# Differential-attention scores: high and low key halves stacked on the contraction axis, with duplicated high query halves and a reordered score product

A Trainium2 kernel in raw Bass, reviewed for correctness before it was run.

## The reference

~~~python
import math
import jax, jax.numpy as jnp
from jax import lax
import numpy as np
D_MODEL = 2048
BATCH = 1
SEQ = 128
DEPTH = 1
DEC_BATCH = 1
DEC_SEQ = 512
PAST_LEN = 256
GRID_W = 64
Q_BLOCK = 128
ROPE_THETA = 10000.0
EPS = 1e-6
H_A = 8
DK_A = 64
DV_A = 2 * DK_A
H_B = 8
KV_B = 2
DH_B = 128
G_B = H_B // KV_B
A_Q = H_A * 2 * DK_A
A_K = H_A * 2 * DK_A
A_V = H_A * DV_A
A_G = H_A * DV_A
B_Q = H_B * DH_B
B_K = KV_B * DH_B
B_V = KV_B * DH_B
B_G = H_B * DH_B
D_IN = A_Q + A_K + A_V + A_G + B_Q + B_K + B_V + B_G
D_MIX = A_V + B_Q
SPLIT_POINTS = [int(s) for s in np.cumsum([A_Q, A_K, A_V, A_G, B_Q, B_K, B_V])]
kernel_name = "hymba_diff_gqa_diffusion_step"
def rms_norm(x, g):
    xf = x.astype(jnp.float32)
    y = xf * lax.rsqrt(jnp.mean(xf * xf, axis=-1, keepdims=True) + EPS)
    return (y * g.astype(jnp.float32)).astype(x.dtype)
def adaln(cond, w_ada_l, b_ada_l):
    mod = jax.nn.silu(cond) @ w_ada_l + b_ada_l
    return jnp.split(mod, 3, axis=-1)
def axial_rope(n_tok, rot_dim):
    n_rows = n_tok // GRID_W
    rows = jnp.repeat(jnp.arange(n_rows, dtype=jnp.float32), GRID_W)
    cols = jnp.tile(jnp.arange(GRID_W, dtype=jnp.float32), n_rows)
    quarter = rot_dim // 4
    inv_freq = 1.0 / (ROPE_THETA ** (jnp.arange(quarter, dtype=jnp.float32) / quarter))
    ang = jnp.concatenate([rows[:, None] * inv_freq, cols[:, None] * inv_freq], axis=-1)
    return jnp.cos(ang), jnp.sin(ang)
def apply_rope(x, cos, sin):
    shape = (1, cos.shape[0]) + (1,) * (x.ndim - 3) + (cos.shape[1],)
    cos = cos.reshape(shape)
    sin = sin.reshape(shape)
    xf = x.astype(jnp.float32)
    x1, x2 = jnp.split(xf, 2, axis=-1)
    out = jnp.concatenate([x1 * cos - x2 * sin, x1 * sin + x2 * cos], axis=-1)
    return out.astype(x.dtype)
def sweep_query_blocks(attend, q):
    b, lq = q.shape[:2]
    nb = lq // Q_BLOCK
    qb = jnp.moveaxis(q.reshape((b, nb, Q_BLOCK) + q.shape[2:]), 1, 0)
    out = lax.map(attend, qb)
    out = jnp.moveaxis(out, 0, 1)
    return out.reshape((b, lq) + out.shape[3:])
def diff_attention(q, k, v, lam):
    scale = 1.0 / math.sqrt(DK_A)
    def attend(qb):
        s = jnp.einsum('bqhcd,bshcd->bhcqs', qb, k).astype(jnp.float32) * scale
        p = jax.nn.softmax(s, axis=-1)
        p = p[:, :, 0] - lam[None, :, None, None] * p[:, :, 1]
        return jnp.einsum('bhqs,bshe->bqhe', p.astype(v.dtype), v)
    return sweep_query_blocks(attend, q)
def gqa_attention(q, k, v):
    b, lq = q.shape[:2]
    q = q.reshape(b, lq, KV_B, G_B, DH_B)
    scale = 1.0 / math.sqrt(DH_B)
    def attend(qb):
        s = jnp.einsum('bqkgd,bskd->bkgqs', qb, k).astype(jnp.float32) * scale
        p = jax.nn.softmax(s, axis=-1)
        return jnp.einsum('bkgqs,bskd->bqkgd', p.astype(v.dtype), v)
    out = sweep_query_blocks(attend, q)
    return out.reshape(b, lq, H_B, DH_B)
def mixer_inputs(h, w_in_l, q_norm_l, k_norm_l):
    b, n = h.shape[:2]
    z = h @ w_in_l
    qa, ka, va, ga, qb, kb, vb, gb = jnp.split(z, SPLIT_POINTS, axis=-1)
    qa = qa.reshape(b, n, H_A, 2, DK_A)
    ka = ka.reshape(b, n, H_A, 2, DK_A)
    va = va.reshape(b, n, H_A, DV_A)
    qb = rms_norm(qb.reshape(b, n, H_B, DH_B), q_norm_l)
    kb = rms_norm(kb.reshape(b, n, KV_B, DH_B), k_norm_l)
    vb = vb.reshape(b, n, KV_B, DH_B)
    return qa, ka, va, ga, qb, kb, vb, gb
def mixer_outputs(oa, ob, ga, gb, subln_l, lam_init, w_out_l):
    b, n = oa.shape[:2]
    oa = rms_norm(oa, subln_l) * (1.0 - lam_init)
    o = jnp.concatenate([oa.reshape(b, n, A_V) * jax.nn.silu(ga),
                         ob.reshape(b, n, B_Q) * jax.nn.silu(gb)], axis=-1)
    return o @ w_out_l
def diff_lambda(lq1, lk1, lq2, lk2, lam_init):
    f = jnp.float32
    return (jnp.exp(jnp.sum(lq1.astype(f) * lk1.astype(f), axis=-1))
            - jnp.exp(jnp.sum(lq2.astype(f) * lk2.astype(f), axis=-1)) + lam_init)
def setup_inputs(seed: int = 0) -> dict:
    key = jax.random.key(seed)
    ks = jax.random.split(key, 24)
    f = jnp.float32
    nrm = lambda k, s: jax.random.normal(k, s, f)
    d = D_MODEL
    return {
        "x_prompt": nrm(ks[0], (BATCH, SEQ, d)),
        "x_sample": nrm(ks[1], (DEC_BATCH, DEC_SEQ, d)),
        "cache_diff_k": nrm(ks[2], (DEC_BATCH, DEPTH, PAST_LEN, H_A, 2 * DK_A)),
        "cache_diff_v": nrm(ks[3], (DEC_BATCH, DEPTH, PAST_LEN, H_A, DV_A)),
        "cache_gqa_k": nrm(ks[4], (DEC_BATCH, DEPTH, PAST_LEN, KV_B, DH_B)),
        "cache_gqa_v": nrm(ks[5], (DEC_BATCH, DEPTH, PAST_LEN, KV_B, DH_B)),
        "c": nrm(ks[6], (DEC_BATCH, d)),
        "c_ctx": nrm(ks[7], (d,)),
        "w_ada": nrm(ks[8], (DEPTH, d, 3 * d)) * (0.5 * d ** -0.5),
        "b_ada": nrm(ks[9], (DEPTH, 3 * d)) * 0.02,
        "g_norm": 1.0 + 0.05 * nrm(ks[10], (DEPTH, d)),
        "w_in": nrm(ks[11], (DEPTH, d, D_IN)) * d ** -0.5,
        "lam_q1": nrm(ks[12], (DEPTH, H_A, DK_A)) * 0.1,
        "lam_k1": nrm(ks[13], (DEPTH, H_A, DK_A)) * 0.1,
        "lam_q2": nrm(ks[14], (DEPTH, H_A, DK_A)) * 0.1,
        "lam_k2": nrm(ks[15], (DEPTH, H_A, DK_A)) * 0.1,
        "subln_g": 1.0 + 0.05 * nrm(ks[16], (DEPTH, DV_A)),
        "q_norm_g": 1.0 + 0.05 * nrm(ks[17], (DEPTH, DH_B)),
        "k_norm_g": 1.0 + 0.05 * nrm(ks[18], (DEPTH, DH_B)),
        "w_out": nrm(ks[19], (DEPTH, D_MIX, d)) * D_MIX ** -0.5,
        "g_final": 1.0 + 0.05 * nrm(ks[20], (d,)),
    }
def reference(x_prompt, x_sample, cache_diff_k, cache_diff_v, cache_gqa_k, cache_gqa_v,
              c, c_ctx, w_ada, b_ada, g_norm, w_in, lam_q1, lam_k1, lam_q2, lam_k2,
              subln_g, q_norm_g, k_norm_g, w_out, g_final):
    xp = x_prompt
    xs = x_sample
    bp, n_ctx = xp.shape[:2]
    bs, n_lat = xs.shape[:2]
    n_past = cache_diff_k.shape[2]
    cos_a, sin_a = axial_rope(n_lat, DK_A)
    cos_b, sin_b = axial_rope(n_lat, DH_B)
    st_dk, st_dv, st_gk, st_gv = [], [], [], []
    for l in range(DEPTH):
        lam_init = 0.8 - 0.6 * math.exp(-0.3 * l)
        lam = diff_lambda(lam_q1[l], lam_k1[l], lam_q2[l], lam_k2[l], lam_init)
        shift, scale, gate = adaln(c_ctx[None, None, :], w_ada[l], b_ada[l])
        h = rms_norm(xp, g_norm[l]) * (1.0 + scale) + shift
        qa, ka, va, ga, qb, kb, vb, gb = mixer_inputs(h, w_in[l], q_norm_g[l], k_norm_g[l])
        oa = diff_attention(qa, ka, va, lam)
        ob = gqa_attention(qb, kb, vb)
        xp = xp + gate * mixer_outputs(oa, ob, ga, gb, subln_g[l], lam_init, w_out[l])
        st_dk.append(ka.reshape(bp, n_ctx, H_A, 2 * DK_A))
        st_dv.append(va)
        st_gk.append(kb)
        st_gv.append(vb)
        shift, scale, gate = adaln(c[:, None, :], w_ada[l], b_ada[l])
        h = rms_norm(xs, g_norm[l]) * (1.0 + scale) + shift
        qa, ka, va, ga, qb, kb, vb, gb = mixer_inputs(h, w_in[l], q_norm_g[l], k_norm_g[l])
        qa = apply_rope(qa, cos_a, sin_a)
        ka = apply_rope(ka, cos_a, sin_a)
        qb = apply_rope(qb, cos_b, sin_b)
        kb = apply_rope(kb, cos_b, sin_b)
        ka_all = jnp.concatenate([ka, cache_diff_k[:, l].reshape(bs, n_past, H_A, 2, DK_A)], axis=1)
        va_all = jnp.concatenate([va, cache_diff_v[:, l]], axis=1)
        kb_all = jnp.concatenate([kb, cache_gqa_k[:, l]], axis=1)
        vb_all = jnp.concatenate([vb, cache_gqa_v[:, l]], axis=1)
        oa = diff_attention(qa, ka_all, va_all, lam)
        ob = gqa_attention(qb, kb_all, vb_all)
        xs = xs + gate * mixer_outputs(oa, ob, ga, gb, subln_g[l], lam_init, w_out[l])
    y_prompt = rms_norm(xp, g_final)
    y_sample = rms_norm(xs, g_final)
    new_diff_k = jnp.stack(st_dk, axis=1)
    new_diff_v = jnp.stack(st_dv, axis=1)
    new_gqa_k = jnp.stack(st_gk, axis=1)
    new_gqa_v = jnp.stack(st_gv, axis=1)
    return (y_prompt, y_sample, new_diff_k, new_diff_v, new_gqa_k, new_gqa_v)
_drawn_inputs = setup_inputs
def setup_inputs(seed=0):
    import zlib
    import numpy as np
    out = dict(_drawn_inputs(seed))
    spreads = {}
    factors = {'cache_diff_k': 2.778,
     'cache_gqa_k': 8.0,
     'cache_gqa_v': 8.0,
     'lam_q1': 6.767,
     'lam_k1': 6.133,
     'lam_q2': 8.0,
     'lam_k2': 8.0,
     'subln_g': 8.0,
     'q_norm_g': 8.0}
    for name, (base, spread) in spreads.items():
        noise = np.random.default_rng([zlib.crc32(name.encode()), seed]).standard_normal(out[name].shape)
        drawn = base * np.exp(spread * noise) if base else spread * noise
        out[name] = __import__('jax').numpy.asarray(drawn.astype(out[name].dtype))
    for name, factor in factors.items():
        out[name] = (out[name] * factor).astype(out[name].dtype)
    return out
~~~

## The kernel before

This version passed the check below.

Parts that the change does not touch are left out, as marked.

~~~python
import math
from contextlib import ExitStack
import numpy as np
import concourse.bass as bass
from concourse import mybir
F32 = mybir.dt.float32
F32R = mybir.dt.float32r
ALU = mybir.AluOpType
ACT = mybir.ActivationFunctionType
AX_X = mybir.AxisListType.X
P = 128
D_MODEL = 2048
KT = D_MODEL // P
TILES = 5
LAT = 4
PAST = 2
NKEY = (LAT + PAST) * P
H_A, DK_A = 8, 64
H_B, KV_B, DH = 8, 2, 128
NCOL = 512
LAM_INIT = 0.8 - 0.6 * math.exp(0.0)
EPS = 1e-6
GRID_W = 64
A_COLS = 4 * H_A * DH
# ... lines 25 to 27 left out
KV_IT = 0
G_IT = 1
D_IT = G_IT + H_B // 2
OUT_IT = D_IT + H_A
OUTS = D_MODEL // NCOL
Y_LEFT = D_MODEL // 2
ITS = OUT_IT + OUTS
RING = 3
W_RING = 4
W_AHEAD = 3
RAW_RING = 2
ADA_RING = 6
GATE_EARLY = [9, 11, 13, 15]
GATE_LATE = [1, 2, 3, 4, 5, 7, 8, 9]
ADA_TILES = [2, 4, 4, 4, 2]
BLOCKS = len(ADA_TILES)
ADA_FIRST = [sum(ADA_TILES[:c]) for c in range(BLOCKS)]
ADA_LOADS = [2 * n for n in ADA_TILES]
ADA_LOAD0 = [sum(ADA_LOADS[:c]) for c in range(BLOCKS)]
HT_GROUPS = 4
FILL_ADA, FILL_COLS = [0, 0, 14, 0], 20
KV_QK_STEP = 13
SPLIT_K = 6
SEGMENTS = [(KV_IT, 0, 2), (G_IT, 0, 2), (KV_IT, 2, SPLIT_K), (G_IT, 2, SPLIT_K), (KV_IT, SPLIT_K, KT), (G_IT, SPLIT_K, KT)]
SEGMENTS += [(it, 0, KT) for it in range(G_IT + 1, ITS)]
PARTS = 4
COPIED, ADDED, LAST_ADDED = (0, 1), (2, 3), (4, 5)
ORDER = [(it, s) for it, k0, k1 in SEGMENTS for s in range(k0, k1)]
SEG_OF = [g for g, (it, k0, k1) in enumerate(SEGMENTS) for s in range(k0, k1)]
EARLY_PAIRS = (SPLIT_K + KT) // 2
# ... lines 58 to 65 left out
MIX = list(range(H_A, H_A + H_B)) + list(range(H_A))
ROW_LAG = 3
N_SPILL = KT - 2
STEPS = {
# ... lines 70 to 73 left out
LAST_STEPS = dict(STEPS)
# ... lines 75 to 80 left out
LAST_PLACES = {11: [1, 3, 4], 12: [2, 3, 4], 13: [3], 14: [3, 4]}
# ... lines 82 to 137 left out
GATE_PLACES = {1: [(1, s) for s in GATE_LATE], 2: [(1, 12), (1, 13)] + [(2, s) for s in GATE_LATE[:6]],
               3: [(2, 10), (2, 11), (2, 12), (2, 13)] + [(3, s) for s in GATE_LATE[:4]]}
GATE_LOAD_AT = {1: [(1, 0), (1, 0), (1, 3), (1, 5)], 2: [(1, 8), (1, 10), (1, 14), (2, 3)],
                3: [(2, 5), (2, 8), (2, 12), (2, 14)]}
GATE_OUT = {1: 11, 2: 9, 3: 6}
GATE_SUMS, GATE_SUM_AT, GATE_ROWS_AT, GATE_OUT_AT, GATE_LOADS = {}, {}, {}, {}, {}
# ... lines 144 to 162 left out
ADA_PIECES, MOD_AT = {}, {}
# ... lines 164 to 203 left out
TURN, PLACE = count_turns()
def build(nc, x_prompt, x_sample, cache_diff_k, cache_diff_v, cache_gqa_k, cache_gqa_v, c, c_ctx, w_ada,
# ... lines 206 to 220 left out
    o_spill = nc.dram_tensor("o_spill", (H_A + H_B, P, TILES * P), F32).ap()
    gate_rows = nc.dram_tensor("gate_rows", (2, D_MODEL), F32).ap()
# ... lines 223 to 307 left out
    with ExitStack() as ctx:
        z_ps = ctx.enter_context(nc.psum_tensor("z_ps", [P, TILES, NCOL], F32))
        ring = [ctx.enter_context(nc.psum_tensor(f"ring{b}", [P, 512], F32)) for b in range(RING)]
        banks = ring + [z_ps[:, t, :] for t in range(TILES)]
        def sem(name):
            return ctx.enter_context(nc.semaphore(name))
        x_in = [sem(f"x_in{t}") for t in range(TILES)]
        vec_in, lam_in, rope_in, norm_in = sem("vec_in"), sem("lam_in"), sem("rope_in"), sem("norm_in")
        ada_in = [sem(f"ada_in{b}") for b in range(ADA_RING)]
        raw_in = [sem(f"raw_in{b}") for b in range(RAW_RING)]
        raw_first = [sem(f"raw_first{b}") for b in range(RAW_RING)]
        ada_used = sem("ada_used")
        id_set = sem("id_set")
        ring_set = sem("ring_set")
        cs_step, cs_ready, mod_ready = sem("cs_step"), sem("cs_ready"), sem("mod_ready")
        x_sq, x_rstd, x_hat = sem("x_sq"), sem("x_rstd"), sem("x_hat")
        h_mod, h_hi, h_lo = sem("h_mod"), sem("h_hi"), sem("h_lo")
        w_hi_done, w_lo_done = sem("w_hi_done"), sem("w_lo_done")
        tile_done, z_full, z_free = sem("tile_done"), sem("z_full"), sem("z_free")
        bank_full = [sem(f"bank_full{b}") for b in range(RING + TILES)]
        bank_free = [sem(f"bank_free{b}") for b in range(RING + TILES)]
        act_chain, dve_chain, pool_chain = sem("act_chain"), sem("dve_chain"), sem("pool_chain")
        kv_in = sem("kv_in")
        qk_ready = sem("qk_ready")
        qk_hi_done = sem("qk_hi_done")
        v_hi_done, v_lo_done = sem("v_hi_done"), sem("v_lo_done")
        sq_ready, zr_ready, zn_ready = sem("sq_ready"), sem("zr_ready"), sem("zn_ready")
        g_exp, g_one, g_inv, g_ready = sem("g_exp"), sem("g_one"), sem("g_inv"), sem("g_ready")
        tail_done, max_ready, exp_done, p_ready = sem("tail_done"), sem("max_ready"), sem("exp_done"), sem("p_ready")
        pt_hi_done = sem("pt_hi_done")
        o_part, o_sq, o_rstd, og_ready = sem("o_part"), sem("o_sq"), sem("o_rstd"), sem("og_ready")
        gr_ready = sem("gr_ready")
        row_out, row_in = ([sem(f"row_{w}{b}") for b in range(2)] for w in ("out", "in"))
        o_hi_done, o_lo_done = sem("o_hi_done"), sem("o_lo_done")
        state_out = sem("state_out")
        lam_ready = sem("lam_ready")
        gate0_in, gate_in = sem("gate0_in"), [sem(f"gate_in{b}") for b in range(2)]
        gate_summed, gate_bias, gate_out = sem("gate_summed"), sem("gate_bias"), sem("gate_out")
        sel_set = sem("sel_set")
        gate_b_in, x_add_in, gf_in = sem("gate_b_in"), sem("x_add_in"), sem("gf_in")
        y_add, y_sq, y_weighted, y_rstd = sem("y_add"), sem("y_sq"), sem("y_weighted"), sem("y_rstd")
        y_left, y_right, y_out = sem("y_left"), sem("y_right"), sem("y_out")
        def wait_full(eng, n):
            b, i = PLACE[n]
            eng.wait_ge(bank_full[b], i + 1)
        def wait_free(eng, n):
            b, i = PLACE[n]
            eng.wait_ge(bank_free[b], i + 1)
        def RB(n):
            return banks[PLACE[n][0]]
        def free_sem(n):
            return bank_free[PLACE[n][0]]
        def wait_tile(eng, q):
# ... lines 361 to 372 left out
                eng.wait_ge(s, n[0])
            return link
        def n_step(a, t):
            return TILES * (a - 1) + t
        def attn_groups_before(a):
            return a - 1
        N_VH = [1 if group_kind(a) == "D" else 2 if group_kind(a) == "KV" else 0 for a in range(OUT_IT)]
        def qk_parts(a):
            n = TURN[("QK", a, 0)]
            g = group_kind(a)
            S, C = LAT * P, PAST * P
            if g == "D":
                return [(n, 0, S, q_hi[0][:, 0:S], q_lo[0][:, 0:S], True),
                        (n + 1, 0, S, k_hi[0][:, 0:S], k_lo[0][:, 0:S], True),
                        (n + 2, 0, C + P, k_hi[0][:, S:S + C + P], k_lo[0][:, S:S + C + P], False),
                        (n + 2, C + P, P, q_hi[0][:, S:S + P], q_lo[0][:, S:S + P], True)]
            if g == "KV":
                return [(n + c, 0, S, k_hi[c][:, 0:S], k_lo[c][:, 0:S], True) for c in range(2)] + \
                    [(n + 2 + c, 0, C + P, k_hi[c][:, S:S + C + P], k_lo[c][:, S:S + C + P], True) for c in range(2)]
            return [(n + c, 0, S, q_hi[c][:, 0:S], q_lo[c][:, 0:S], True) for c in range(2)] + \
                [(n + 2, P * c, P, q_hi[c][:, S:S + P], q_lo[c][:, S:S + P], c == 1) for c in range(2)]
        QKP = [len(qk_parts(a)) for a in range(OUT_IT)]
        def t_parts(a, t):
            n = TURN[("T", a, t)]
            hs = range(heads(a))
            if t == 0:
                return [(n, c, 0, 1, P * c, c == heads(a) - 1) for c in hs]
            return [(n + 2 * c + j // 4, c, j, m, 0, True) for c in hs for j, m in ((0, 4), (4, 2))]
        PT_BEFORE = {}
        npt = 0
        for it_ in range(ITS):
            for s_ in range(KT):
                for kind_, a_, t_ in steps_at(it_, s_):
                    if kind_ == "T":
                        PT_BEFORE[(a_, t_)] = npt
                        npt += len(t_parts(a_, t_)) if group_kind(a_) == "G" else 0
        V_DONE, OG_DONE, G_DONE, ROW_DONE = [], [], [], []
        v = o_ = gg = ro = 0
        for a in range(OUT_IT):
            v += 2 * N_VH[a]
            V_DONE.append(v)
            if group_kind(a) != "KV":
                o_ += TILES if group_kind(a) == "D" else 0
# ... lines 416 to 420 left out
        STATE_DONE = [32 * (1 + max(0, a - D_IT + 1)) for a in range(OUT_IT)]
        KV_LOADED = [32 * (1 + max(0, a - D_IT + 1)) for a in range(OUT_IT)]
        SPILLS = [N_SPILL - H_B // 2, H_B // 2]
        def before(table, a):
            return table[a - 1] if a else 0
        def zs_free(eng, it):
# ... lines 427 to 429 left out
            eng.wait_ge(state_out, STATE_DONE[it - 1])
            wait_free(eng, TURN[("QK", it - 1, 0)] + banks_of("QK", it - 1, 0) - 1)
        def wait_outputs(eng, a, t):
            if group_kind(a) == "G":
# ... lines 434 to 444 left out
        def load_w(eng, j):
# ... lines 446 to 450 left out
            if D_IT <= it < OUT_IT:
                for u in range(2):
                    eng.dma_start(dst[:, u, :].rearrange("p (s c) -> p s c", s=4),
                                  wa_v[it - D_IT, :, s + u]).then_inc(landed, 16)
                return
            if it == KV_IT:
                for u in range(2):
                    eng.dma_start(dst[:, u, :], w_v[:, s + u, KB0:KB0 + NCOL]).then_inc(landed, 16)
            elif it < D_IT:
                for u, c0 in enumerate((QB0, GB0)):
# ... lines 461 to 463 left out
            else:
                c0 = NCOL * (it - OUT_IT)
                for u in range(2):
                    eng.dma_start(dst[:, u, :], wo_v[:, MIX[s + u], c0:c0 + NCOL]).then_inc(landed, 16)
        def h_copies(eng_copy, eng, t, odd):
            per = KT // HT_GROUPS
            for g in range(odd, HT_GROUPS, 2):
                n = TURN[("HT", HT_GROUPS * t + g)]
                wait_full(eng, n)
                eng_copy(xn_t[:, per * g:per * (g + 1), P * t:P * (t + 1)],
                         RB(n)[:, :].rearrange("p (k q) -> p k q", k=per)).then_inc(free_sem(n), 1)
        @block.sync
        def _(sp):
# ... lines 477 to 502 left out
            for t in range(TILES):
                dst = y_prompt[0] if t == 0 else y_sample[0, P * (t - 1):P * t, :]
                sp.wait_ge(y_left, t + 1)
                sp.dma_start(dst[:, 0:Y_LEFT], y_sb[:, t, 0:Y_LEFT]).then_inc(y_out, 16)
                if t < TILES - 1:
                    sp.wait_ge(y_right, t + 1)
                    sp.dma_start(dst[:, Y_LEFT:], y_sb[:, t, Y_LEFT:]).then_inc(y_out, 16)
            sp.wait_ge(y_out, 32 * TILES)
        @block.tensor
        def _(pe):
# ... lines 513 to 517 left out
            def filled(ins, n):
                ins.then_inc(bank_full[PLACE[n][0]], 1)
            def split_matmul(out, hi_l, lo_l, hi_r, lo_r, start=True, stop=True):
                pe.matmul(out, hi_l, hi_r, start=start, stop=False)
                pe.matmul(out, hi_l, lo_r, start=False, stop=False)
# ... lines 523 to 575 left out
            def project(q, after):
# ... lines 577 to 585 left out
                for t in range(TILES):
# ... lines 587 to 595 left out
                    after(t)
            def transpose(bank, col, src):
                return pe.transpose(bank[:, col:col + P], src, ident[:, :])
            def step_qk(a, part):
# ... lines 600 to 603 left out
                    if g != "G":
                        pe.wait_ge(kv_in, KV_LOADED[a])
                bank = claim(n)
                if part < 2:
                    for t in range(1, TILES):
                        ins = transpose(bank, P * (t - 1), zs[:, t, DH * part:DH * (part + 1)])
                elif g == "G":
                    for c_ in range(2):
                        ins = transpose(bank, P * c_, zs[:, 0, DH * c_:DH * (c_ + 1)])
                else:
                    c_ = part - 2 if g == "KV" else 0
                    for j in range(PAST):
                        transpose(bank, P * j, kv_raw[:, 0, j, DH * c_:DH * (c_ + 1)])
                    if g == "KV":
                        ins = transpose(bank, P * PAST, zs[:, 0, DH * c_:DH * (c_ + 1)])
                    else:
                        transpose(bank, P * PAST, zs[:, 0, DH:2 * DH])
                        ins = transpose(bank, P * PAST + P, zs[:, 0, 0:DH])
                filled(ins, n)
            def s_pair(n, t, tails):
                q0 = P * (t - 1) if t else LAT * P
                rows = [slice(DK_A * c_, DK_A * (c_ + 1)) for c_ in range(2)]
                terms = ((q_hi, k_hi), (q_hi, k_lo), (q_lo, k_hi))
                def product(out, c_, i, k0, kn, turn=None):
                    of_q, of_k = terms[i]
                    ins = pe.matmul(out, of_q[0][rows[c_], q0:q0 + P], of_k[0][rows[c_], k0:k0 + kn],
                                    start=(i == 0), stop=(i == 2))
                    if turn is not None and i == 2:
                        filled(ins, turn)
                    return ins
                if t == 0:
                    outs = [claim(n + c_)[:, 0:P] for c_ in range(2)]
                    for i in range(3):
                        for c_ in range(2):
                            product(outs[c_], c_, i, NKEY, P, n + c_)
                    return
                main = [claim(n)[:, 0:512], claim(n + 1)[:, 0:512]]
                rest = claim(n + 2)
                tail = [rest[:, 256 * c_:256 * (c_ + 1)] for c_ in range(2)]
                for c_, of_tail, i in ((0, 0, 0), (1, 1, 0), (1, 1, 1), (0, 0, 1), (1, 1, 2), (1, 0, 0), (0, 0, 2), (1, 0, 1),
                                       (0, 1, 0), (0, 1, 1), (1, 0, 2), (0, 1, 2)):
                    if of_tail:
                        if c_ == 0 and i == 0:
                            pe.wait_ge(tail_done, tails)
                        ins = product(tail[c_], c_, i, 512, NKEY - 512, n + 2 if c_ == 0 else None)
                        if c_ == 1 and i == 2:
                            ins.then_inc(tail_done, 1)
                    else:
                        product(main[c_], c_, i, 0, 512, n + c_)
            def step_s(a, t, part):
                n = TURN[("S", a, t)] + part
                if t == 0 and part == 0:
                    for u in range(3):
                        wait_free(pe, TURN[("QK", a, 0)] + u)
                if group_kind(a) == "D":
                    s_pair(TURN[("S", a, t)], t, LAT * (a - D_IT) + t)
                    return
                if t == 0:
                    c_, k0, kn, q0 = part, NKEY, P, LAT * P
                else:
                    (c_, u), q0 = divmod(part, 2), P * (t - 1)
                    k0, kn = ((0, 512), (512, NKEY - 512))[u]
                kh = (a - G_IT) // 2
                filled(split_matmul(claim(n)[:, 0:kn], q_hi[c_][:, q0:q0 + P], q_lo[c_][:, q0:q0 + P],
                                    k_hi[kh][:, k0:k0 + kn], k_lo[kh][:, k0:k0 + kn]), n)
            def step_t(a, t, part):
                if part == 0:
                    pe.wait_ge(p_ready, n_step(a, t) + 1)
                turn = TURN[("T", a, t)] + part
                bank = claim(turn)
                for n, c_, j0, m, col, _ in t_parts(a, t):
                    for j in range(m if n == turn else 0):
                        ins = transpose(bank, col + P * j, s_sb[:, t % 2, c_, P * (j0 + j):P * (j0 + j + 1)])
                filled(ins, turn)
            def step_v(a, t):
                n = TURN[("V", a, t)]
                pe.wait_ge(v_lo_done, V_DONE[a])
# ... lines 681 to 763 left out
        def _(act):
            link = linker(act, act_chain)
            def copy(out, in_, **kw):
                return act.activation(out, in_, ACT.Copy, **kw)
            wait_free(act, TURN["VEC"])
# ... lines 769 to 790 left out
            def split_w(kg):
# ... lines 792 to 796 left out
                if kg >= W_RING:
                    wait_tile(act, kg - W_RING)
                copy(w_hi[:, kg % W_RING, :], w_raw[:, j % RAW_RING, kg % 2, :]).then_inc(w_hi_done, 1)
            def z_part(g, t):
                act.wait_ge(z_full, TILES * g + t + 1)
                copy(part_of(SEGMENTS[g][0])[:, t, :], z_ps[:, t, :]).then_inc(z_free, 1)
            def z_out(it, t):
                act.wait_ge(z_full, z_turn(it, t))
                copy(zs[:, t, :], z_ps[:, t, :]).then_inc(z_free, 1)
            def v_hi(a):
                g = group_kind(a)
                if g == "G":
                    return
                act.wait_ge(z_free, z_turn(a, TILES - 1))
                if g == "D":
                    copy(v_f[:, 0:TILES, :], zs[:, :, 2 * DH:3 * DH]).then_inc(v_lo_done, 1)
                    act.wait_ge(kv_in, KV_LOADED[a])
                    copy(v_f[:, TILES:, :], kv_raw[:, 1, :, 0:DH]).then_inc(v_lo_done, 1)
                    return
                for c_ in range(N_VH[a]):
                    v0 = (2 * DH if g == "D" else 2 * DH + DH * c_)
                    copy(v_hl[c_][:, 0:TILES, 0:DH], zs[:, :, v0:v0 + DH]).then_inc(v_hi_done, 1)
                act.wait_ge(kv_in, KV_LOADED[a])
                for c_ in range(N_VH[a]):
                    copy(v_hl[c_][:, TILES:, 0:DH], kv_raw[:, 1, :, DH * c_:DH * (c_ + 1)]).then_inc(v_hi_done, 1)
            def gate_exp(a):
                if group_kind(a) == "KV":
                    return
                act.wait_ge(z_free, z_turn(a, TILES - 1))
                wait_outputs(act, a - 1, TILES - 1)
                w = DH * heads(a)
                act.activation(sg[:, :, 0:w], zs[:, :, NCOL - w:NCOL], ACT.Exp, scale=-1.0).then_inc(g_exp, 1)
            def qk_his(a):
                for n, col, w, hi, _, _ in qk_parts(a):
                    wait_full(act, n)
                    copy(hi, RB(n)[:, col:col + w]).then_inc(qk_hi_done, 1)
            def scores_out(a, t):
                n = TURN[("S", a, t)]
                if group_kind(a) == "G" and t == 0:
                    act.wait_ge(zr_ready, a + 1)
                if group_kind(a) == "D":
                    for c_ in range(2):
                        wait_full(act, n + c_)
                        kn = 512 if t else P
                        copy(s_sb[:, t % 2, c_, 0:kn], RB(n + c_)[:, 0:kn],
                             scale=DK_A ** -0.5).then_inc(free_sem(n + c_), 1)
                    if t:
                        wait_full(act, n + 2)
                        copy(s_sb[:, t % 2, :, 512:NKEY], RB(n + 2)[:, :].rearrange("p (c k) -> p c k", c=2),
                             scale=DK_A ** -0.5).then_inc(free_sem(n + 2), 1)
                    return
                for c_ in range(2):
                    for k0, kn in [(0, P)] if t == 0 else [(0, 512), (512, 256)]:
                        wait_full(act, n)
                        copy(s_sb[:, t % 2, c_, k0:k0 + kn], RB(n)[:, 0:kn],
                             scale=stat[:, 1, 2 * t + c_:2 * t + c_ + 1]).then_inc(free_sem(n), 1)
                        n += 1
            def exps(a, t):
# ... lines 855 to 861 left out
            def pt_his(a, t):
                for n, c_, j0, w, col, _ in t_parts(a, t):
                    wait_full(act, n)
                    keys = slice(P * j0, P * (j0 + w))
                    if group_kind(a) == "D":
                        copy(pt_f[:, keys], RB(n)[:, col:col + P * w]).then_inc(free_sem(n), 1)
                    else:
                        copy(pt_hi[c_][:, keys], RB(n)[:, col:col + P * w]).then_inc(pt_hi_done, 1)
            def o_low(a, t):
                n = TURN[("V", a, t)]
# ... lines 872 to 878 left out
                if group_kind(a) == "D":
                    copy(o_sum[:, t % 2, 0:DH], RB(n)[:, 0:DH]).then_inc(free_sem(n), 1)
                    return
                copy(o_sum[:, t % 2, 0:DH * h].rearrange("p (c d) -> p c d", c=h),
# ... lines 883 to 891 left out
            def rows_out(a):
                n = TURN[("O", a, 0)]
                for c_ in range(heads(a)):
                    r = before(ROW_DONE, a) + c_
                    if r < N_SPILL:
# ... lines 897 to 900 left out
                        wait_full(act, n)
                        copy(row_st[:, c_, P:], RB(n)[:, 0:LAT * P]).then_inc(free_sem(n), 1)
                        wait_full(act, n + 1)
                        copy(row_st[:, c_, 0:P], RB(n + 1)[:, 0:P]).then_inc(free_sem(n + 1), 1)
                    else:
                        wait_tile(act, KT * OUT_IT - 1)
                        wait_full(act, n)
                        copy(xt_hi[:, r, P:], RB(n)[:, 0:LAT * P]).then_inc(o_hi_done, 1)
                        wait_full(act, n + 1)
                        copy(xt_hi[:, r, 0:P], RB(n + 1)[:, 0:P]).then_inc(o_hi_done, 1)
                    n += 2
            def row_hi(r):
                act.wait_ge(row_in[r % 2], 16 * (r // 2 + 1))
                wait_tile(act, KT * (OUT_IT - 1) + r)
                copy(xt_hi[:, r, :], row_st[:, r % 2, :]).then_inc(o_hi_done, 1)
            def squares(m):
                cc, t = divmod(m, TILES)
# ... lines 918 to 922 left out
            def final_scale(t):
                cols = y_sb[:, t, 0:Y_LEFT]
                act.wait_ge(y_rstd, t + 1)
                if t == 0:
                    act.wait_ge(y_weighted, OUTS - 1)
                copy(cols, cols, scale=stat[:, 1, t:t + 1]).then_inc(y_left, 1)
            for kg in range(2):
                split_w(kg)
# ... lines 931 to 996 left out
            act.wait_ge(y_right, TILES)
            act.dma_start(y_sample[0, P * (LAT - 1):P * LAT, Y_LEFT:], y_sb[:, TILES - 1, Y_LEFT:]).then_inc(y_out, 16)
        @block.vector
        def _(dve):
# ... lines 1001 to 1004 left out
            wait_full(dve, n)
            dve.tensor_copy(vec[:, :], RB(n)[:, 0:96]).then_inc(free_sem(n), 1)
            wait_free(dve, n)
            dve.wait_ge(cs_step, 1)
# ... lines 1009 to 1011 left out
            def modulation_rows(c_):
                n = TURN[("ADA", c_)]
                wait_full(dve, n)
                dve.tensor_copy(ada_rows[:, :], RB(n)[:, :]).then_inc(free_sem(n), 1)
            def modulation_columns(c_):
                n = TURN[("COLS", c_)]
# ... lines 1018 to 1032 left out
                link(dve.scalar_tensor_tensor(of_a, scale, 1.0, vec_of(48 + KT), ALU.add, ALU.add))
                dve.tensor_tensor(of_b, shift, vec_of(48), ALU.add).then_inc(free_sem(n), 1)
                dve.tensor_tensor(of_a, of_a, vec_of(32), ALU.mult).then_inc(mod_ready, 1)
            for t in range(TILES):
                dve.wait_ge(x_rstd, t + 1)
                dve.tensor_scalar(x_sb[:, t, :], x_sb[:, t, :], stat[:, 1, t:t + 1], None, ALU.mult).then_inc(x_hat, 1)
                if t:
                    h_copies(dve.tensor_copy, dve, t - 1, 1)
# ... lines 1041 to 1058 left out
            def split_h(kt):
# ... lines 1060 to 1062 left out
                dve.tensor_tensor(xt_lo[:, kt, :], row_st[:, kt % 2, :], xt_hi[:, kt, :].bitcast(F32),
                                  ALU.subtract).then_inc(h_lo, 1)
            def split_w(kg):
                dve.wait_ge(w_hi_done, kg + 1)
                b = kg % W_RING
                dve.tensor_tensor(w_lo[:, b, :], w_raw[:, kg // 2 % RAW_RING, kg % 2, :], w_hi[:, b, :].bitcast(F32),
                                  ALU.subtract).then_inc(w_lo_done, 1)
            def z_add(g, t):
                it = SEGMENTS[g][0]
# ... lines 1072 to 1086 left out
            def rotate(a):
# ... lines 1088 to 1107 left out
                link(dve.tensor_tensor(tmp[3], x2, cos, ALU.mult))
                link(dve.tensor_tensor(x1, tmp[0], tmp[1], ALU.subtract))
                dve.tensor_tensor(x2, tmp[2], tmp[3], ALU.add).then_inc(qk_ready, 1)
            def v_lo(a):
                g = group_kind(a)
                if g != "KV":
                    return
                done = V_DONE[a] - 2 * N_VH[a]
                for c_ in range(N_VH[a]):
                    v0 = (2 * DH if g == "D" else 2 * DH + DH * c_)
                    dve.wait_ge(v_hi_done, done + c_ + 1)
                    dve.tensor_tensor(v_hl[c_][:, 0:TILES, DH:], zs[:, :, v0:v0 + DH],
                                      v_hl[c_][:, 0:TILES, 0:DH].bitcast(F32), ALU.subtract).then_inc(v_lo_done, 1)
                for c_ in range(N_VH[a]):
                    dve.wait_ge(v_hi_done, done + N_VH[a] + c_ + 1)
                    dve.tensor_tensor(v_hl[c_][:, TILES:, DH:], kv_raw[:, 1, :, DH * c_:DH * (c_ + 1)],
                                      v_hl[c_][:, TILES:, 0:DH].bitcast(F32), ALU.subtract).then_inc(v_lo_done, 1)
            def gate_inverse(a, t):
                w = DH * heads(a)
                dve.wait_ge(g_one, attn_groups_before(a) + 1)
                dve.reciprocal(sg[:, t, 0:w], sg[:, t, 0:w]).then_inc(g_inv, 1)
            def qk_los(a):
                q0 = sum(QKP[:a])
                turns = [part[0] for part in qk_parts(a)]
                for n, col, w, hi, lo, last in qk_parts(a):
                    dve.wait_ge(qk_hi_done, q0 + max(i for i, m in enumerate(turns) if m == n) + 1)
                    ins = dve.tensor_tensor(lo, RB(n)[:, col:col + w], hi.bitcast(F32), ALU.subtract)
                    if last:
                        ins.then_inc(free_sem(n), 1)
            def score_max(a, t):
                m = n_step(a, t)
                n = TURN[("S", a, t)]
                for u in range(banks_of("S", a, t)):
                    wait_free(dve, n + u)
                dve.tensor_reduce(nmax[:, t, :], s_sb[:, t % 2, :, 0:(NKEY if t else P)], AX_X, ALU.max,
                                  negate=True).then_inc(max_ready, 1)
            def combine(a, t):
                m = n_step(a, t)
                b = t
                dve.wait_ge(exp_done, 2 * m + 2)
                ins = dve.reciprocal(rden[:, b, :], den[:, b, :])
                if group_kind(a) == "G":
                    ins.then_inc(p_ready, 1)
                    return
                link(ins)
                link(dve.tensor_scalar(fac[:, b, 0:1], rden[:, b, 1:2], den[:, b, 0:1], lam[:, 1, a - D_IT:a - D_IT + 1], ALU.mult,
                                       ALU.mult))
                kn = NKEY if t else P
                e1, e2 = s_sb[:, t % 2, 0, 0:kn], s_sb[:, t % 2, 1, 0:kn]
                dve.scalar_tensor_tensor(e1, e2, fac[:, b, 0:1], e1, ALU.mult, ALU.add).then_inc(p_ready, 1)
            def pt_los(a, t):
# ... lines 1159 to 1161 left out
                for n, c_, j0, w, col, last in t_parts(a, t):
                    dve.wait_ge(pt_hi_done, PT_BEFORE[(a, t)] + max(i for i, m in enumerate(turns) if m == n) + 1)
                    keys = slice(P * j0, P * (j0 + w))
                    ins = dve.tensor_tensor(pt_lo[c_][:, keys], RB(n)[:, col:col + P * w],
                                            pt_hi[c_][:, keys].bitcast(F32), ALU.subtract)
                    if last:
                        ins.then_inc(free_sem(n), 1)
            def o_high(a, t):
                n = TURN[("V", a, t)]
# ... lines 1171 to 1176 left out
                dve.tensor_tensor(o, RB(n)[:, 0:2 * DH * h].rearrange("p (c u d) -> p c u d", c=h, u=2)[:, :, 0, :],
                                  o, ALU.add).then_inc(free_sem(n), 1)
            def gate_scale(a, t):
                if group_kind(a) != "G":
# ... lines 1181 to 1186 left out
            def gated_turned(a, t):
# ... lines 1188 to 1193 left out
                dve.tensor_tensor(row_st[:, :, P * t:P * (t + 1)], o_sum[:, t % 2, :].rearrange("p (c q) -> p c q", c=2),
                                  RB(n)[:, 0:2 * P].rearrange("p (c q) -> p c q", c=2), ALU.mult).then_inc(free_sem(n), 1)
            def gated(a, t):
                if group_kind(a) == "G":
# ... lines 1198 to 1200 left out
                if t == 0 and group_kind(a - 1) == "D":
                    wait_full(dve, TURN[("O", a - 1, 0)] + 1)
                dve.wait_ge(o_rstd, m - n_step(D_IT, 0) + 1)
                dve.scalar_tensor_tensor(og[:, t, 0:DH], o_sum[:, t % 2, 0:DH], rstd[:, t, 1:2], sg[:, t, 0:DH], ALU.mult,
                                         ALU.mult).then_inc(og_ready, 1)
            def rows_lo(a):
                n = TURN[("O", a, 0)]
                for c_ in range(heads(a)):
                    r = before(ROW_DONE, a) + c_
                    if r >= N_SPILL:
                        for u, tok in enumerate((slice(P, None), slice(0, P))):
                            dve.wait_ge(o_hi_done, N_SPILL + 2 * (r - N_SPILL) + u + 1)
                            w = LAT * P if u == 0 else P
                            ins = dve.tensor_tensor(xt_lo[:, r, tok], RB(n + u)[:, 0:w],
                                                    xt_hi[:, r, tok].bitcast(F32), ALU.subtract)
                            ins.then_inc(free_sem(n + u), 1)
                    n += 2
            def row_lo(r):
                dve.wait_ge(o_hi_done, r + 1)
                dve.tensor_tensor(xt_lo[:, r, :], row_st[:, r % 2, :], xt_hi[:, r, :].bitcast(F32),
                                  ALU.subtract).then_inc(o_lo_done, 1)
            def gate_rows_out(cc):
                n = TURN[("GATE", cc)]
# ... lines 1224 to 1226 left out
                for j in range(4):
                    rows = slice(32 * j, 32 * j + 2)
                    ins = dve.tensor_tensor(ada_rows[rows, cols], RB(n)[rows, 0:P], ada_rows[rows, cols], ALU.add)
                ins.then_inc(free_sem(n), 1)
            def gated_y(cc, t):
                dve.wait_ge(z_full, z_turn(OUT_IT + cc, t))
                cols = y_sb[:, t, NCOL * cc:NCOL * (cc + 1)]
                dve.tensor_tensor(cols, z_ps[:, t, :], gate_b[:, 0 if t else 1, :], ALU.mult).then_inc(z_free, 1)
            def add_x(cc, t):
                cols = y_sb[:, t, NCOL * cc:NCOL * (cc + 1)]
                dve.wait_ge(z_free, z_turn(OUT_IT + cc, t))
                dve.tensor_tensor(cols, cols, x_add[:, t, :], ALU.add).then_inc(y_add, 1)
            def weight_y(cc):
                dve.wait_ge(gf_in, 16)
# ... lines 1241 to 1372 left out
        def _(pool):
# ... lines 1374 to 1401 left out
            def load_kv(a):
# ... lines 1403 to 1416 left out
                for u, src in enumerate((dk_v, dv_v) if g == "D" else (gk_v, gv_v)):
                    if g == "D":
                        pool.dma_start(kv_raw[:, u, :, 0:DH], src[:, :, a - D_IT, :]).then_inc(kv_in, 16)
                    else:
                        pool.dma_start(kv_raw[:, u].rearrange("p j (h d) -> p j h d", h=2), src).then_inc(kv_in, 16)
            def state(it):
                g = group_kind(it)
                if g == "D":
                    pool.wait_ge(z_free, z_turn(it, 0))
                    pool.dma_start(new_dk[0, 0, :, it - D_IT, :], zs[:, 0, DH:2 * DH]).then_inc(state_out, 16)
                    pool.dma_start(new_dv[0, 0, :, it - D_IT, :], zs[:, 0, 2 * DH:3 * DH]).then_inc(state_out, 16)
                elif g == "KV":
                    pool.wait_ge(zn_ready, 1)
                    pool.dma_start(new_gk[0, 0].rearrange("s h d -> s (h d)"), zs[:, 0, 0:2 * DH]).then_inc(state_out, 16)
                    pool.dma_start(new_gv[0, 0].rearrange("s h d -> s (h d)"), zs[:, 0, 2 * DH:]).then_inc(state_out, 16)
            def gate_one(a):
                pool.wait_ge(g_exp, attn_groups_before(a) + 1)
                w = DH * heads(a)
                pool.tensor_scalar(sg[:, :, 0:w], sg[:, :, 0:w], 1.0, None, ALU.add).then_inc(g_one, 1)
            def gate_mul(a, t):
                w = DH * heads(a)
# ... lines 1438 to 1443 left out
            def o_root(a, t):
                if group_kind(a) != "D":
                    return
                pool.wait_ge(o_sq, TILES * (a - D_IT) + t + 1)
                link(inv_root(rstd[:, t, 0:1], ms[:, t, 0:1], 1, DH))
                pool.tensor_tensor(rstd[:, t, 1:2], rstd[:, t, 0:1], rden[:, t, 0:1],
# ... lines 1450 to 1469 left out
            def load_out_operands(cc):
                if cc:
                    pool.wait_ge(y_add, TILES * cc)
                else:
                    pool.wait_ge(state_out, STATE_DONE[OUT_IT - 1])
                    pool.wait_ge(o_lo_done, N_SPILL)
                    pool.wait_ge(g_ready, G_DONE[OUT_IT - 1])
                    wait_free(pool, TURN[("QK", OUT_IT - 1, 0)] + 2)
                cols = slice(NCOL * cc, NCOL * (cc + 1))
                pool.dma_start(x_add[:, 0, :], x_prompt[0, :, cols]).then_inc(x_add_in, 16)
                pool.dma_start(x_add[:, 1:, :], xs_v[:, :, cols]).then_inc(x_add_in, 16)
            def load_gate_rows(cc):
                pool.wait_ge(gate_out, 64 * (cc + 1))
# ... lines 1483 to 1588 left out
_INS = ["x_prompt", "x_sample", "cache_diff_k", "cache_diff_v", "cache_gqa_k", "cache_gqa_v", "c", "c_ctx", "w_ada",
        "b_ada", "g_norm", "w_in", "lam_q1", "lam_k1", "lam_q2", "lam_k2", "subln_g", "q_norm_g", "k_norm_g",
        "w_out", "g_final"]
_OUTS = [(1, P, D_MODEL), (1, LAT * P, D_MODEL), (1, 1, P, H_A, DH), (1, 1, P, H_A, DH), (1, 1, P, KV_B, DH),
# ... lines 1593 to 1603 left out
def kernel(**inputs):
# ... lines 1605 to 1612 left out
    for name, a in arrays.items():
        args.append(nc.dram_tensor(name, a.shape, mybir.dt.from_np(a.dtype), kind="ExternalInput").ap())
    for i, shape in enumerate(_OUTS):
        args.append(nc.dram_tensor(f"out_{i}_dram", shape, F32, kind="ExternalOutput").ap())
# ... lines 1617 to 1620 left out
~~~

## The change

For the differential heads each component uses only 64 of the 128 contraction rows, so the three split products of a score ran as half-height matmuls. The change keeps one query and one key buffer per component: the key buffer holds the high part in the component's own rows and the low part in the other 64, and the query buffer holds the high part twice. One full-height matmul then gives high·high plus high·low, and one half-height matmul adds low·high. The tail products of both components share a PSUM bank, with one clearing matmul and a semaphore that keeps the two row tiles apart.

~~~diff
--- before.py
+++ after.py
@@ -329,8 +329,9 @@
         act_chain, dve_chain, pool_chain = sem("act_chain"), sem("dve_chain"), sem("pool_chain")
         kv_in = sem("kv_in")
         qk_ready = sem("qk_ready")
         qk_hi_done = sem("qk_hi_done")
+        q_twice = sem("q_twice")
         v_hi_done, v_lo_done = sem("v_hi_done"), sem("v_lo_done")
         sq_ready, zr_ready, zn_ready = sem("sq_ready"), sem("zr_ready"), sem("zn_ready")
         g_exp, g_one, g_inv, g_ready = sem("g_exp"), sem("g_one"), sem("g_inv"), sem("g_ready")
         tail_done, max_ready, exp_done, p_ready = sem("tail_done"), sem("max_ready"), sem("exp_done"), sem("p_ready")
@@ -390,9 +391,15 @@
                 return [(n + c, 0, S, k_hi[c][:, 0:S], k_lo[c][:, 0:S], True) for c in range(2)] + \
                     [(n + 2 + c, 0, C + P, k_hi[c][:, S:S + C + P], k_lo[c][:, S:S + C + P], True) for c in range(2)]
             return [(n + c, 0, S, q_hi[c][:, 0:S], q_lo[c][:, 0:S], True) for c in range(2)] + \
                 [(n + 2, P * c, P, q_hi[c][:, S:S + P], q_lo[c][:, S:S + P], c == 1) for c in range(2)]
-        QKP = [len(qk_parts(a)) for a in range(OUT_IT)]
+        LOW, HIGH = slice(0, DK_A), slice(DK_A, P)
+        HALVES = (LOW, HIGH)
+        def qk_halves(a):
+            n = TURN[("QK", a, 0)]
+            S, C = LAT * P, PAST * P
+            return [("q", n, 0, S, 0), ("k", n + 1, 0, S, 0), ("k", n + 2, 0, C + P, S), ("q", n + 2, C + P, P, S)]
+        QKP = [8 if group_kind(a) == "D" else len(qk_parts(a)) for a in range(OUT_IT)]
         def t_parts(a, t):
             n = TURN[("T", a, t)]
             hs = range(heads(a))
             if t == 0:
@@ -621,42 +628,45 @@
                         ins = transpose(bank, P * PAST + P, zs[:, 0, 0:DH])
                 filled(ins, n)
             def s_pair(n, t, tails):
                 q0 = P * (t - 1) if t else LAT * P
-                rows = [slice(DK_A * c_, DK_A * (c_ + 1)) for c_ in range(2)]
-                terms = ((q_hi, k_hi), (q_hi, k_lo), (q_lo, k_hi))
-                def product(out, c_, i, k0, kn, turn=None):
-                    of_q, of_k = terms[i]
-                    ins = pe.matmul(out, of_q[0][rows[c_], q0:q0 + P], of_k[0][rows[c_], k0:k0 + kn],
-                                    start=(i == 0), stop=(i == 2))
-                    if turn is not None and i == 2:
+                def whole(out, c_, k0, kn, start=True):
+                    pe.matmul(out, q_hi[c_][:, q0:q0 + P], k_hi[c_][:, k0:k0 + kn], start=start, stop=False,
+                              skip_group_check=True)
+                def low(out, c_, k0, kn, turn=None):
+                    rows = HALVES[c_]
+                    ins = pe.matmul(out, q_lo[0][rows, q0:q0 + P], k_hi[c_][rows, k0:k0 + kn], start=False, stop=True,
+                                    skip_group_check=True)
+                    if turn is not None:
                         filled(ins, turn)
                     return ins
                 if t == 0:
                     outs = [claim(n + c_)[:, 0:P] for c_ in range(2)]
-                    for i in range(3):
-                        for c_ in range(2):
-                            product(outs[c_], c_, i, NKEY, P, n + c_)
+                    for c_ in range(2):
+                        whole(outs[c_], c_, NKEY, P)
+                    for c_ in range(2):
+                        low(outs[c_], c_, NKEY, P, n + c_)
                     return
                 main = [claim(n)[:, 0:512], claim(n + 1)[:, 0:512]]
                 rest = claim(n + 2)
                 tail = [rest[:, 256 * c_:256 * (c_ + 1)] for c_ in range(2)]
-                for c_, of_tail, i in ((0, 0, 0), (1, 1, 0), (1, 1, 1), (0, 0, 1), (1, 1, 2), (1, 0, 0), (0, 0, 2), (1, 0, 1),
-                                       (0, 1, 0), (0, 1, 1), (1, 0, 2), (0, 1, 2)):
-                    if of_tail:
-                        if c_ == 0 and i == 0:
-                            pe.wait_ge(tail_done, tails)
-                        ins = product(tail[c_], c_, i, 512, NKEY - 512, n + 2 if c_ == 0 else None)
-                        if c_ == 1 and i == 2:
-                            ins.then_inc(tail_done, 1)
-                    else:
-                        product(main[c_], c_, i, 0, 512, n + c_)
+                for c_ in range(2):
+                    whole(tail[c_], c_, 512, NKEY - 512, start=(c_ == 0))
+                for c_ in range(2):
+                    whole(main[c_], c_, 0, 512)
+                low(tail[0], 0, 512, NKEY - 512).then_inc(tail_done, 1)
+                low(main[1], 1, 0, 512, n + 1)
+                low(main[0], 0, 0, 512, n)
+                pe.wait_ge(tail_done, tails)
+                low(tail[1], 1, 512, NKEY - 512, n + 2)
             def step_s(a, t, part):
                 n = TURN[("S", a, t)] + part
                 if t == 0 and part == 0:
                     for u in range(3):
                         wait_free(pe, TURN[("QK", a, 0)] + u)
                 if group_kind(a) == "D":
+                    if t == 0:
+                        pe.wait_ge(q_twice, 2 * (a - D_IT + 1))
                     s_pair(TURN[("S", a, t)], t, LAT * (a - D_IT) + t)
                     return
                 if t == 0:
                     c_, k0, kn, q0 = part, NKEY, P, LAT * P
@@ -826,8 +836,15 @@
                 wait_outputs(act, a - 1, TILES - 1)
                 w = DH * heads(a)
                 act.activation(sg[:, :, 0:w], zs[:, :, NCOL - w:NCOL], ACT.Exp, scale=-1.0).then_inc(g_exp, 1)
             def qk_his(a):
+                if group_kind(a) == "D":
+                    for of, n, col, w, at_col in qk_halves(a):
+                        wait_full(act, n)
+                        for c_, rows in enumerate(HALVES):
+                            dst = (q_hi if of == "q" else k_hi)[c_]
+                            copy(dst[rows, at_col:at_col + w], RB(n)[rows, col:col + w]).then_inc(qk_hi_done, 1)
+                    return
                 for n, col, w, hi, _, _ in qk_parts(a):
                     wait_full(act, n)
                     copy(hi, RB(n)[:, col:col + w]).then_inc(qk_hi_done, 1)
             def scores_out(a, t):
@@ -1127,8 +1144,22 @@
                 dve.wait_ge(g_one, attn_groups_before(a) + 1)
                 dve.reciprocal(sg[:, t, 0:w], sg[:, t, 0:w]).then_inc(g_inv, 1)
             def qk_los(a):
                 q0 = sum(QKP[:a])
+                if group_kind(a) == "D":
+                    halves = qk_halves(a)
+                    for i, (of, n, col, w, at_col) in enumerate(halves):
+                        dve.wait_ge(qk_hi_done, q0 + (2 * i + 2 if n != halves[-1][1] else QKP[a]))
+                        cols = slice(at_col, at_col + w)
+                        for c_, rows in enumerate(HALVES):
+                            hi = (q_hi if of == "q" else k_hi)[c_]
+                            out = q_lo[0][rows, cols] if of == "q" else hi[HALVES[1 - c_], cols]
+                            ins = dve.tensor_tensor(out, RB(n)[rows, col:col + w], hi[rows, cols].bitcast(F32), ALU.subtract)
+                        if i != 2:
+                            ins.then_inc(free_sem(n), 1)
+                    for c_, rows in enumerate(HALVES):
+                        dve.tensor_copy(q_hi[c_][HALVES[1 - c_], :], q_hi[c_][rows, :].bitcast(F32)).then_inc(q_twice, 1)
+                    return
                 turns = [part[0] for part in qk_parts(a)]
                 for n, col, w, hi, lo, last in qk_parts(a):
                     dve.wait_ge(qk_hi_done, q0 + max(i for i, m in enumerate(turns) if m == n) + 1)
                     ins = dve.tensor_tensor(lo, RB(n)[:, col:col + w], hi.bitcast(F32), ALU.subtract)
~~~

## The check

The check is the build for the chip, then a run in the instruction-level simulator with its race detector on. The run must end, and the outputs must be finite and agree with the reference within bounds. The ways it can end:

A. it passes
B. a data race: two accesses to the same memory (SBUF, PSUM or DRAM) that nothing orders, a PSUM bank conflict among them
C. a semaphore race: a wait that different increments can meet, or an increment or clear that is not ordered with a wait and can change what the wait sees
D. deadlock or hang: instructions wait on each other for ever, whether the build finds the cycle, the simulator stops, or the run times out
E. NaN or inf turns up in an output or on the way
F. wrong values: finite, but they differ from the reference by more than the check allows
G. a read of memory that was never written or still holds another tile's data, or an access out of bounds
H. the build refuses the kernel: no space, an operand or instruction that the hardware rules do not allow, or a check of the builder such as low-precision accumulation
I. the chip stops the program with an error

## The review, before the run

**Algebra and layout.** `qk_his` writes component c into `dst[rows, ...]` of `q_hi[c]` and `k_hi[c]`. `qk_los` writes the key remainder to `hi[HALVES[1 - c_], cols]`, and the final `tensor_copy` duplicates the high query. `whole` therefore sums q_hi·k_hi + q_hi·k_lo over 128 rows. `low` adds q_lo·k_hi from rows `HALVES[c_]`. These are the same three terms as before. All operands stay in the same split format, and copying an already rounded value is exact.

**Coverage.** Query columns 0:512 and 512:640 and key columns 0:512 and 512:896 are written in both halves. The `:` in the query copy needs `q_hi` to be exactly 640 wide. The allocation is not shown, but no code shown indexes past 640.

**Counts on `qk_hi_done`.** ACT makes 8 increments per D group, and `QKP` is 8 there. DVE waits for q0+2, q0+4, q0+8, q0+8, so both copies out of a bank finish before DVE reads it. ACT and DVE never read one bank together. The last wait also covers the reads in the query copies.

**Bank frees.** `if i != 2` gives one free each for n, n+1 and n+2, as before. The increment sits on the second of two in-order DVE instructions; the old `False`/`True` pair on n+2 relied on the same thing.

**`q_twice`.** DVE adds 2 per D group. PE waits for `2 * (a - D_IT + 1)` at t = 0, before any score product. There is one incrementing engine and no cycle, because `qk_los` waits only on ACT copies that follow the transposes.

**Reuse of the buffers.**
- ACT overwrites `q_hi`/`k_hi` after `wait_full` on the new transposes, which follow the previous group's score matmuls on PE.
- DVE's writes into the other halves come after `qk_hi_done`, so they inherit that order.
- DVE's reads of the previous group precede PE's score products through the free waits and `q_twice`.
- The new exposure is the G to D step: `q_hi[1]` is now rewritten after QK part 0, and `k_hi[1]`, last read by group a = 4, is rewritten at all. This is safe if every S part of group 4 is issued before QK(5, 0). Index 0 of `q_hi` already needed nearly the same order, and G to G already rewrites `q_hi[1]`.

**Shared tail bank.** `whole(tail[0])` has start=True with 128 output partitions. By the Trainium skill's "PSUM — Partial Sum Buffer", that clears the written bits of the whole 2 KiB bank in all four quadrants. `whole(tail[1], start=False)` on disjoint columns 256:512 then overwrites, and no later start touches that bank. Both `low` products accumulate.

**Row tiles.** The same page says writes from different row tiles to one bank collide.
- `low(tail[0])` uses rows 0:64 and `low(tail[1])` rows 64:128. The increment on the first and `pe.wait_ge(tail_done, tails)` before the second separate them.
- `tail_done` rises once per t = 1..4, so 4·(a−D_IT)+t is reached exactly by this call's own increment.
- Full-height matmuls share rows with every `low`, so those pairs serialise. The concurrent `low` pairs go to different banks.
- At t = 0 the two outputs are in separate banks.

**Fullness.** `n + 2` is signalled by `low(tail[1])`, after the wait that proves `low(tail[0])` finished. `n` and `n + 1` are signalled by their own last products. Completing n+1 before n is harmless, since each bank has its own semaphore and all claims are made first.

**Instruction rules.** The shifted DVE writes start at partition 0 or 64 with 64 lanes. Each subtraction's PSUM and SBUF inputs start at the same partition, so no instruction has two SBUF inputs in different quadrants. Half-height matmuls at rows 0 and 64 were already used. `skip_group_check` must be a known argument; it suits a group opened without start.

**Least trust.** The G to D reuse of index 1 of `q_hi` and `k_hi` deserves the least, because the step tables and any aliasing of those buffers are not shown. Next is the bank-wide clear that `start=(c_ == 0)` relies on.

Chances: A 83%, B 6%, C 1%, D 1%, E 1%, F 3%, G 1%, H 4%, I 0%.

Forecast: A

## The result

The version passed the check.

## An earlier try

An earlier version of this change failed with a data race:

~~~text
PsumBankConflict: PSUM bank conflict (core 0): PE WRITE(ring1) and the earlier PE WRITE(ring1) both use PSUM bank 6, partitions 0-31, and nothing orders them: the earlier instruction is PE instruction #2522 and engine PE is only synchronized with PE instructions through #2500. PSUM collision: two Tensor Engine matmuls from different row tiles (stationary operands at SBUF partitions 0 and 64, tiling mode 64x128) write the same PSUM bank quadrant (partitions 0-127 and 0-127) without ordering. The PE array runs different row tiles of one tiling mode concurrently; on trn2 this is NRT error 1004 (PSUM_COLLISION) at 4 or more fp32 columns per matmul and silently wrong sums at 1-2 columns. Order the two with a semaphore wait, or put them on different banks. (neuron-cc's scheduler fences such pairs, in a pass concourse does not run; Tile serializes the accesses to each PSUM bank.)
Prior Instruction I-3736 :  PE Matmult out=[dt.float32@ring1_set:[[512, 128], [1, 256]]] in=[dt.float32r@k_hi0_61_set+512:[[896, 64], [1, 256]], dt.float32r@q_lo0_60_set:[[640, 64], [1, 128]]] start_tensor_calc=False stop_tensor_calc=True tile_size=(64, 128) tile_position=(0, 0) 
[cut]
~~~

From that version to this one:

~~~diff
--- before.py
+++ after.py
@@ -328,19 +328,19 @@
         bank_free = [sem(f"bank_free{b}") for b in range(RING + TILES)]
         act_chain, dve_chain, pool_chain = sem("act_chain"), sem("dve_chain"), sem("pool_chain")
         kv_in = sem("kv_in")
         qk_ready = sem("qk_ready")
         qk_hi_done = sem("qk_hi_done")
         q_twice = sem("q_twice")
         v_hi_done, v_lo_done = sem("v_hi_done"), sem("v_lo_done")
         sq_ready, zr_ready, zn_ready = sem("sq_ready"), sem("zr_ready"), sem("zn_ready")
         g_exp, g_one, g_inv, g_ready = sem("g_exp"), sem("g_one"), sem("g_inv"), sem("g_ready")
-        max_ready, exp_done, p_ready = sem("max_ready"), sem("exp_done"), sem("p_ready")
+        tail_done, max_ready, exp_done, p_ready = sem("tail_done"), sem("max_ready"), sem("exp_done"), sem("p_ready")
         pt_hi_done = sem("pt_hi_done")
         o_part, o_sq, o_rstd, og_ready = sem("o_part"), sem("o_sq"), sem("o_rstd"), sem("og_ready")
         gr_ready = sem("gr_ready")
         row_out, row_in = ([sem(f"row_{w}{b}") for b in range(2)] for w in ("out", "in"))
         o_hi_done, o_lo_done = sem("o_hi_done"), sem("o_lo_done")
         state_out = sem("state_out")
         lam_ready = sem("lam_ready")
         gate0_in, gate_in = sem("gate0_in"), [sem(f"gate_in{b}") for b in range(2)]
         gate_summed, gate_bias, gate_out = sem("gate_summed"), sem("gate_bias"), sem("gate_out")
@@ -621,56 +621,58 @@
                     c_ = part - 2 if g == "KV" else 0
                     for j in range(PAST):
                         transpose(bank, P * j, kv_raw[:, 0, j, DH * c_:DH * (c_ + 1)])
                     if g == "KV":
                         ins = transpose(bank, P * PAST, zs[:, 0, DH * c_:DH * (c_ + 1)])
                     else:
                         transpose(bank, P * PAST, zs[:, 0, DH:2 * DH])
                         ins = transpose(bank, P * PAST + P, zs[:, 0, 0:DH])
                 filled(ins, n)
-            def s_pair(n, t):
+            def s_pair(n, t, tails):
                 q0 = P * (t - 1) if t else LAT * P
                 def whole(out, c_, k0, kn, start=True):
                     pe.matmul(out, q_hi[c_][:, q0:q0 + P], k_hi[c_][:, k0:k0 + kn], start=start, stop=False,
                               skip_group_check=True)
                 def low(out, c_, k0, kn, turn=None):
                     rows = HALVES[c_]
                     ins = pe.matmul(out, q_lo[0][rows, q0:q0 + P], k_hi[c_][rows, k0:k0 + kn], start=False, stop=True,
                                     skip_group_check=True)
                     if turn is not None:
                         filled(ins, turn)
+                    return ins
                 if t == 0:
                     outs = [claim(n + c_)[:, 0:P] for c_ in range(2)]
                     for c_ in range(2):
                         whole(outs[c_], c_, NKEY, P)
                     for c_ in range(2):
                         low(outs[c_], c_, NKEY, P, n + c_)
                     return
                 main = [claim(n)[:, 0:512], claim(n + 1)[:, 0:512]]
                 rest = claim(n + 2)
                 tail = [rest[:, 256 * c_:256 * (c_ + 1)] for c_ in range(2)]
                 for c_ in range(2):
                     whole(tail[c_], c_, 512, NKEY - 512, start=(c_ == 0))
                 for c_ in range(2):
                     whole(main[c_], c_, 0, 512)
-                for c_ in range(2):
-                    low(main[c_], c_, 0, 512, n + c_)
-                for c_ in range(2):
-                    low(tail[c_], c_, 512, NKEY - 512, n + 2 if c_ else None)
+                low(tail[0], 0, 512, NKEY - 512).then_inc(tail_done, 1)
+                low(main[1], 1, 0, 512, n + 1)
+                low(main[0], 0, 0, 512, n)
+                pe.wait_ge(tail_done, tails)
+                low(tail[1], 1, 512, NKEY - 512, n + 2)
             def step_s(a, t, part):
                 n = TURN[("S", a, t)] + part
                 if t == 0 and part == 0:
                     for u in range(3):
                         wait_free(pe, TURN[("QK", a, 0)] + u)
                 if group_kind(a) == "D":
                     if t == 0:
                         pe.wait_ge(q_twice, 2 * (a - D_IT + 1))
-                    s_pair(TURN[("S", a, t)], t)
+                    s_pair(TURN[("S", a, t)], t, LAT * (a - D_IT) + t)
                     return
                 if t == 0:
                     c_, k0, kn, q0 = part, NKEY, P, LAT * P
                 else:
                     (c_, u), q0 = divmod(part, 2), P * (t - 1)
                     k0, kn = ((0, 512), (512, NKEY - 512))[u]
                 kh = (a - G_IT) // 2
                 filled(split_matmul(claim(n)[:, 0:kn], q_hi[c_][:, q0:q0 + P], q_lo[c_][:, q0:q0 + P],
                                     k_hi[kh][:, k0:k0 + kn], k_lo[kh][:, k0:k0 + kn]), n)
~~~

## Which parts matter

Each of these was run through the same check:

- the change without its part at lines 830 to 1131 (from `for n, col, w, hi, _, _ in qk_parts(a):`) of the kernel before: deadlocked ("DeadlockException: Deadlock detected! / simulate(): machine quiescent with 9 timeline(s) still parked — deadlock: /   core 0 I-11502: parked on SemWait { wait: SyncWait { sync_type: semaphore, id: 144, ant_name: Some("bank_free0"), wait_mode: sem_ge_imm, wait_value: Some(73), wait_reg: None }, receive_overhead_ns: 11 }")

## Why

**The shared tail bank is the place that failed once.** `tail[0]` and `tail[1]` are two column ranges of one bank, `rest`. Their `low` products use rows 0:64 and 64:128, which are two row tiles.

The earlier try issued those two back to back and stopped with "two Tensor Engine matmuls from different row tiles". The prior instruction it prints reads `k_hi0_61_set+512` and `q_lo0_60_set` with 64 rows. That is `low(tail[0], ...)` at q0 = 0, so t = 1.

The passing version puts `.then_inc(tail_done, 1)` on that matmul and `pe.wait_ge(tail_done, tails)` in front of `low(tail[1], ...)`. Each of t = 1..4 increments once. `tails = LAT * (a - D_IT) + t` is therefore 1..4 in the first differential group and 5..8 in the second, each met only by the call's own increment. Being on one engine was not enough order.

The other adjacent `low` pairs go to different banks: n+2 with n+1, n+1 with n, n with n+2. The full-height products also share a bank with a `low`. The detector did not stop at those pairs in either version.

**Written bits.** `whole(tail[c_], c_, 512, NKEY - 512, start=(c_ == 0))` clears once, through the first product. The Trainium skill's "PSUM — Partial Sum Buffer" says such a clear covers the whole bank in every quadrant written. The second product finds its bits clear and overwrites its own columns. With start=True on both, the second clear would make `low(tail[0])` overwrite, leaving only the low·high term: finite wrong scores (not run).

**Splitting out of the QK banks.** ACT makes 2·4 = 8 increments per differential group, and `QKP` is 8. DVE waits for q0+2, q0+4, then q0+8 twice, through `2 * i + 2 if n != halves[-1][1] else QKP[a]`. The third part must wait for 8, because the fourth shares its bank. A plain 2i+2 = 6 there would let DVE read bank n+2 while ACT still copies the queries out of it, a collision by the same page (not run).

`if i != 2` keeps one free for that bank. The free on part 3 follows part 2 in DVE order.

**From the split to the scores.** The key remainders lie in the other half of `k_hi`. PE reaches them only after three `wait_free` calls on the QK banks. The duplicated queries need `q_twice`. In code order, PE's `pe.wait_ge(q_twice, 2 * (a - D_IT + 1))` stands in `step_s` at t = 0, before `s_pair`. DVE's two increments stand last in `qk_los` of the same group. Inside `qk_los` DVE waits on ACT's copies alone, so this code adds no wait of DVE on PE's scores; the order of the steps before it is left out above, and the passing run shows that no cycle closes.

The run without the ACT and DVE parts deadlocked. Those parts hold the only `q_twice` increments, so by the code PE waits for DVE for ever at the first differential group. The printed waiter is another one, on `bank_free0`.

**Reuse of the buffers.** ACT overwrites `q_hi` and `k_hi` only after `wait_full` on the group's transposes, and DVE follows through `qk_hi_done`. This is safe if the previous group's score products precede those transposes on PE. The step tables are left out above, so the passing run closes this rather than a printed line.

**Not settled.** The left-out run removed two hunks at once and says nothing about single lines. It does not name the engine parked on `bank_free0`. No run isolates the `start` flag, the count of 8 or `skip_group_check`.

## On a chip

By the Trainium skill's "PSUM — Partial Sum Buffer", two row tiles of one tiling mode writing one bank and quadrant at once raise error 1004 on silicon at 4 or more fp32 columns per matmul (256 here) and give silently wrong sums at 1-2; the semaphore orders that pair there as well. A full-height and a half-height product into one bank are different tiling modes. The detector accepted them, but nothing shown measures that pair on a chip, nor whether the change is faster.

## The review in hindsight

The review was right with A. The deciding step was the row-tile check: "The increment on the first and `pe.wait_ge(tail_done, tails)` before the second separate them." That is exactly the pair on which the earlier try failed. Counting the wait as met "exactly by this call's own increment" closed both the race and the hang.

The `qk_hi_done` count, 8 increments against waits of 2, 4, 8 and 8, was worked with numbers and holds. The `q_twice` paragraph correctly made it the link between DVE and PE. The left-out run fits that.

One step was asserted rather than shown: "Full-height matmuls share rows with every `low`, so those pairs serialise." No line was quoted for it. The earlier try fits it as far as the detector goes, because full-height products into the same bank came before the first `low(tail[0])` and the detector stopped only at the half-height pair; it does not show that the pairs serialise on silicon.

Naming the reuse of index 1 of `q_hi` and `k_hi` as the least trusted place was fair, since the step tables are left out above.

## What to carry to other kernels

When matmuls are cut to part of the contraction rows, list every pair that writes one PSUM bank from different row tiles. Where the two share a tiling mode and a bank quadrant, put a semaphore between them, for instance raised by the first matmul itself, or use separate banks: one engine's program order did not satisfy the detector. When accumulation groups that share a bank and a quadrant are interleaved, let only the first matmul there clear the written bits, and check that its output covers every quadrant the later groups write and that the groups use disjoint columns. When one engine gains a wait on a new semaphore, check that the other engine's increments come in the same change and match per group, since the run without them hung.
